# A change to a kernel

A Trainium2 kernel in Tile. Each change is traced through the code before it is run; then its result is given, and at the end why.

## The inputs

From the reference program:

~~~python
D_MODEL = 2048
BATCH = 1
SEQ = 256
DEPTH = 2
W_CONV = D_MODEL // 2
HEAD_DIM = 64
N_Q_HEADS = (D_MODEL // 2) // HEAD_DIM
N_KV_HEADS = N_Q_HEADS // 4
GQA_GROUP = N_Q_HEADS // N_KV_HEADS
W_ATT = N_Q_HEADS * HEAD_DIM
W_KV = N_KV_HEADS * HEAD_DIM
W_MIX = W_CONV + W_ATT
IN_SPLITS = [W_CONV, W_CONV, W_CONV, W_ATT, W_KV, W_KV, W_ATT]
W_IN = sum(IN_SPLITS)
CONV_WIDTH = 31
CONV_PAD = CONV_WIDTH // 2
WINDOW = 128
BLK = 128
NUM_BUCKETS = 32
MAX_DISTANCE = 128
PLE_DIM = 256
EPS = 1e-6
NEG = -1e30
N_MIXERS = 2
BLOCK = 128
NEG_INF = -1e30
RMS_EPS = 1e-6
FOX_HEAD_DIM = 64
FOX_HEADS = D_MODEL // FOX_HEAD_DIM
FOX_WIDTH = FOX_HEADS * FOX_HEAD_DIM
FOX_IN = 4 * FOX_WIDTH + FOX_HEADS
SWA_HEAD_DIM = 64
SWA_Q_HEADS = D_MODEL // SWA_HEAD_DIM
SWA_KV_HEADS = SWA_Q_HEADS // 8
SWA_GROUP = SWA_Q_HEADS // SWA_KV_HEADS
SWA_WINDOW = 128
SWA_WIDTH = SWA_Q_HEADS * SWA_HEAD_DIM
SWA_KV_WIDTH = SWA_KV_HEADS * SWA_HEAD_DIM
ROPE_THETA = 500000.0
def setup_inputs(seed=0):
    out = dict(first_inputs(seed))
    for name, value in second_inputs(seed + 1).items():
        if name != "x":
            out[name + "_2"] = value
    return out
def setup_inputs(seed=0):
    import zlib
    import numpy as np
    out = dict(_drawn_inputs(seed))
    spreads = {}
    factors = {'norm_g': 5.873,
     'conv_b': 4.519,
     'cln_g': 7.49,
     'cln_b': 8.0,
     'sink': 8.0,
     'pe_g': 4.456,
     'norm_g_2': 6.484,
     'swa_sinks_2': 35.066,
     'final_g_2': 7.501}
    for name, (base, spread) in spreads.items():
        noise = np.random.default_rng([zlib.crc32(name.encode()), seed]).standard_normal(out[name].shape)
        drawn = base * np.exp(spread * noise) if base else spread * noise
        out[name] = __import__('jax').numpy.asarray(drawn.astype(out[name].dtype))
    for name, factor in factors.items():
        out[name] = (out[name] * factor).astype(out[name].dtype)
    return out
~~~

## The kernel

This version passes the check below. Parts that the changes do not touch are left out, as marked.

~~~python
from contextlib import ExitStack
import numpy as np
import concourse.bass as bass
import concourse.tile as tile
from concourse import mybir
from concourse._compat import with_exitstack
from concourse.masks import make_identity
F32 = mybir.dt.float32
F32R = mybir.dt.float32r
AF = mybir.ActivationFunctionType
ALU = mybir.AluOpType
PSUM = bass.MemoryType.PSUM
DRAM = bass.MemoryType.DRAM
P = 128
T = 256
D = 2048
KC = D // P
NP = KC // 2
EPS = 1e-6
NEG = -1e30
TAPS = 31
PAD = TAPS // 2
AW = T + 2 * PAD
ROPE_HALF = 8
ROPE_THETA = 500000.0
CONV_PER_TICK = 4
WAIT_P, WAIT_V = 4, 2
@with_exitstack
def block_kernel(ctx: ExitStack, tc: tile.TileContext, I, out):
    nc = tc.nc
    V, A, G, PE = nc.vector, nc.scalar, nc.gpsimd, nc.tensor
    def pool(name, bufs, **kw):
        return ctx.enter_context(tc.tile_pool(name=name, bufs=bufs, **kw))
    cp = pool("const", 1)
    hp = pool("state", 1)
    opp = pool("operand", 1)
    wp = pool("weights", 1)
    ap_ = pool("attn", 1)
# ... lines 39 to 41 left out
    def work(name, shape=(P, 2, T)):
        return ap_.tile(list(shape), F32, tag=name, bufs=3 if name == "t" else 2, name=name)
    def mm_bank():
        return pp.tile([P, 2, T], F32, tag="mm", bufs=2, name="mm")
    def s_bank():
        return pp.tile([P, 2, T], F32, tag="s", bufs=2, name="s")
    def pt_bank():
        return pp.tile([P, 2, T], F32, tag="pt", bufs=2, name="pt")
    def o_bank():
        return pp.tile([P, 2, T], F32, tag="o", bufs=1, name="o")
    def cv_bank():
        return pp.tile([P, 2, T], F32, tag="cv", bufs=1, name="cv")
    def op_pair():
        hi = opp.tile([P, 2, T], F32R, tag="oh", bufs=12, name="oh")
        lo = opp.tile([P, 2, T], F32R, tag="ol", bufs=12, name="ol")
        return hi, lo
    background = []
    def start(gen, delay=0):
        background.append([delay, gen])
    def tick():
        for item in list(background):
            item[0] -= 1
            while item[0] <= 0:
                try:
                    item[0] = next(item[1])
                except StopIteration:
                    background.remove(item)
                    break
    def drain(gens=None):
        while any(gens is None or item[1] in gens for item in background):
            tick()
    h = [hp.tile([P, 2, T], F32, tag=f"h{j}", name=f"h{j}") for j in range(NP)]
    vec = cp.tile([P, 8, KC], F32, name="vec")
    cvec = cp.tile([P, 3, 2, 8], F32, name="cvec")
    sinkb = cp.tile([P, 2, 16], F32, name="sinkb")
    ssinkb = cp.tile([P, 32], F32, name="ssinkb")
    nsinkb = cp.tile([P, 2, 16], F32, name="nsinkb")
    nssinkb = cp.tile([P, 32], F32, name="nssinkb")
    bf = cp.tile([32, 1], F32, name="bf")
    mask = cp.tile([P, T], F32, name="mask")
    rbx = cp.tile([33, 16], F32, name="rbx")
    selr = cp.tile([P, 32], F32, name="selr")
    sel = cp.tile([P, 32], F32R, name="sel")
    ident = cp.tile([P, P], F32, name="ident")
    ones = cp.tile([P, 2], F32, name="ones")
    onesq = cp.tile([P, P], F32, name="onesq")
    cwh = cp.tile([P, 2, 8, TAPS], F32, name="cwh")
    chalf = cp.tile([P, 3, 2, 8], F32, name="chalf")
    peh = cp.tile([P, 2, KC], F32, name="peh")
    fgn = cp.tile([P, KC], F32, name="fgn")
    bd = dp.tile([16, 512], F32, name="bd")
    bdr = dp.tile([16, P, 512], F32, name="bdr")
    def load_h(js):
        for j in js:
            nc.sync.dma_start(out=h[j], in_=I["x"][:, 2 * j:2 * j + 2, :])
    def load_consts():
        nc.sync.dma_start(out=cvec, in_=I["cvec"])
        cw = work("t", (P, 2, 8, TAPS))
        nc.sync.dma_start(out=cw, in_=I["convw"])
        V.tensor_scalar(out=cwh, in0=cw, scalar1=0.5, scalar2=None, op0=ALU.mult)
        V.tensor_scalar(out=chalf, in0=cvec, scalar1=0.5, scalar2=None, op0=ALU.mult)
    def load_more_consts():
# ... lines 104 to 111 left out
        V.tensor_scalar(out=nsinkb, in0=sinkb, scalar1=-1.0, scalar2=None, op0=ALU.mult)
        V.tensor_scalar(out=nssinkb, in0=ssinkb, scalar1=-1.0, scalar2=None, op0=ALU.mult)
        V.tensor_scalar(out=peh, in0=vec[:, 2:4, :], scalar1=0.5, scalar2=None, op0=ALU.mult)
        V.tensor_tensor(out=fgn, in0=vec[:, 4, :], in1=vec[:, 5, :], op=ALU.mult)
        V.tensor_copy(out=sel, in_=selr)
        yield 2
        ps = o_bank()
        PE.matmul(out=ps[0:16].rearrange("p a t -> p (a t)"), lhsT=rbx, rhs=onehot,
                  start=True, stop=True)
        brow = work("t", (16, 512))
        V.tensor_copy(out=brow, in_=ps[0:16].rearrange("p a t -> p (a t)"))
        nc.sync.dma_start(out=bd, in_=brow)
        for g in range(4):
            yield 5
            nc.sync.dma_start(out=bdr[4 * g:4 * g + 4].rearrange("h p t -> p h t"),
                              in_=bd[None, 4 * g:4 * g + 4, :].broadcast_to([P, 4, 512]))
    def load_bias(g2):
        b = ap_.tile([P, 2, 3 * P], F32, tag="bias", bufs=2, name="bias")
        base = bdr[2 * g2:2 * g2 + 2]
        src = bass.AP(tensor=base.tensor, offset=base.offset + 127,
                      ap=[[511, P], [512 * P, 2], [1, 3 * P]])
        nc.sync.dma_start(out=b, in_=src)
        return b
    count = [0]
    early = {}
    def load_unit(src):
        raw = wp.tile([P, 1024], F32, tag="wraw", bufs=4, name="wraw")
        nc.sync.dma_start(out=raw, in_=src)
        return raw
    def unit(src, pool_every, key=None):
        raw = early.pop(key) if key in early else load_unit(src)
        hi = wp.tile([P, 1024], F32R, tag="whi", bufs=3, name="whi")
        lo = wp.tile([P, 1024], F32R, tag="wlo", bufs=3, name="wlo")
        A.copy(out=hi, in_=raw)
        count[0] += 1
        eng = G if pool_every and count[0] % pool_every == 0 else V
        eng.tensor_tensor(out=lo, in0=raw, in1=hi.bitcast(F32), op=ALU.subtract)
        return hi, lo
    def gemm_half(ps, w, chunk, a, kh, op, pool_every, first, last):
        hi, lo = unit(w[chunk, kh], pool_every, key=(w.tensor.name, w.offset, chunk, kh))
        for k in range(8):
            c = kh * 8 + k
            xh, xl = op[c // 2][0][:, c % 2, :], op[c // 2][1][:, c % 2, :]
            PE.matmul(out=ps[:, a, :], lhsT=hi[:, k * P:(k + 1) * P], rhs=xh,
                      start=(first and k == 0), stop=False)
            PE.matmul(out=ps[:, a, :], lhsT=hi[:, k * P:(k + 1) * P], rhs=xl,
                      start=False, stop=False)
        for k in range(8):
            c = kh * 8 + k
            xh = op[c // 2][0][:, c % 2, :]
            PE.matmul(out=ps[:, a, :], lhsT=lo[:, k * P:(k + 1) * P], rhs=xh,
                      start=False, stop=(last and k == 7))
        tick()
    def gemm_pair(w, pair, op, pool_every, khs=(0, 1)):
        ps = mm_bank()
        for a in range(2):
            for n, kh in enumerate(khs):
                gemm_half(ps, w, 2 * pair + a, a, kh, op, pool_every, n == 0, n == 1)
        return ps
    def gemm_two_pairs(w, pairs, op, pool_every, khs=(0, 1), before_second=None):
        ps = [mm_bank(), mm_bank()]
        order = [(0, 0, 0), (1, 0, 0), (0, 0, 1), (0, 1, 0), (0, 1, 1), (1, 0, 1), (1, 1, 0),
                 (1, 1, 1)]
        for i, (b, a, n) in enumerate(order):
            if n == 1 and before_second is not None:
                before_second()
                before_second = None
            gemm_half(ps[b], w, 2 * pairs[b] + a, a, khs[n], op, pool_every, n == 0, n == 1)
            if i == 4:
                yield ps[0]
        yield ps[1]
    def gemm_all(w, op, pool_every, khs=(0, 1), before_second=None, n=NP):
        yield from gemm_two_pairs(w, (0, 1), op, pool_every, khs, before_second)
        for j in range(2, n):
            yield gemm_pair(w, j, op, pool_every, khs)
    def gemm_tok(w, op, pool_every, second):
        pss = [mm_bank()[:, 0, :], second()[:, 0, :]]
        for u in range(4):
            hi, lo = unit(w[u], pool_every)
            for k in range(4):
                c = 4 * u + k
                for t in range(2):
                    xh = op[c // 2][0][:, c % 2, t * P:(t + 1) * P]
                    xl = op[c // 2][1][:, c % 2, t * P:(t + 1) * P]
                    wh, wl = hi[:, k * T:(k + 1) * T], lo[:, k * T:(k + 1) * T]
                    PE.matmul(out=pss[t], lhsT=xh, rhs=wh, start=(c == 0), stop=False)
                    PE.matmul(out=pss[t], lhsT=xl, rhs=wh, start=False, stop=False)
                    PE.matmul(out=pss[t], lhsT=xh, rhs=wl, start=False, stop=(c == KC - 1))
            tick()
        return pss
    def bc2(t):
        return t[:, None, :].broadcast_to([P, 2, T])
    def times_R(ps, R):
        z = work("z")
        V.tensor_tensor(out=z, in0=ps, in1=bc2(R), op=ALU.mult)
        return z
    def split_into(hi, lo, src, scale=None):
        if scale is None:
            A.copy(out=hi, in_=src)
            V.tensor_tensor(out=lo, in0=src, in1=hi.bitcast(F32), op=ALU.subtract)
        else:
            A.activation(out=hi, in_=src, func=AF.Copy, scale=scale)
            V.scalar_tensor_tensor(out=lo, in0=src, scalar=scale, in1=hi.bitcast(F32),
                                   op0=ALU.mult, op1=ALU.subtract)
    def split(src, scale=None):
        hi, lo = op_pair()
        split_into(hi, lo, src, scale)
        return hi, lo
    def scaled_split(src, gcols, on_dve=False):
        hi, lo = op_pair()
        for a in range(2):
# ... lines 223 to 232 left out
    class SumSq:
        def __init__(self, tag="acc"):
            self.tag, self.acc = tag, None
        def add(self, src, gcols=None):
            first = self.acc is None
            if first:
                self.acc = ap_.tile([P, 2, T], F32, tag=self.tag, bufs=1, name="acc")
                sq = self.acc
            else:
                sq = work("t")
            if gcols is None:
                A.activation(out=sq, in_=src, func=AF.Square)
            else:
                for a in range(2):
                    A.activation(out=sq[:, a, :], in_=src[:, a, :], func=AF.Square,
                                 scale=gcols[:, a:a + 1])
            if not first:
                V.tensor_tensor(out=self.acc, in0=self.acc, in1=sq, op=ALU.add)
        def fold(self):
            V.tensor_tensor(out=self.acc[:, 0, :], in0=self.acc[:, 0, :], in1=self.acc[:, 1, :],
                            op=ALU.add)
        def add_chunk(self, src):
            sq = work("t", (P, T))
            A.activation(out=sq, in_=src, func=AF.Square)
            V.tensor_tensor(out=self.acc[:, 0, :], in0=self.acc[:, 0, :], in1=sq, op=ALU.add)
        def token_sums(self):
            ps = o_bank()
            for t in range(2):
                PE.matmul(out=ps[:, 0, 2 * t:2 * t + 2], lhsT=self.acc[:, 0, t * P:(t + 1) * P],
                          rhs=ones, start=True, stop=True)
            return ps[:, 0, 0:4:2]
    def rsqrt_small(v, n):
        y = sp.tile([P, n], F32, tag="rs_y", bufs=4, name="rs_y")
        iv, iy = v.bitcast(mybir.dt.int32), y.bitcast(mybir.dt.int32)
        V.tensor_scalar(out=iy, in0=iv, scalar1=1, scalar2=None, op0=ALU.arith_shift_right)
        V.tensor_scalar(out=iy, in0=iy, scalar1=-1, scalar2=0x5F3759DF, op0=ALU.mult, op1=ALU.add)
        for _ in range(3):
            t1 = sp.tile([P, n], F32, tag="rs_t", bufs=4, name="rs_t")
            V.tensor_tensor(out=t1, in0=y, in1=y, op=ALU.mult)
            V.scalar_tensor_tensor(out=t1, in0=t1, scalar=-0.5, in1=v, op0=ALU.mult, op1=ALU.mult)
            y2 = sp.tile([P, n], F32, tag="rs_y", bufs=4, name="rs_y")
# ... lines 274 to 276 left out
    def mean_eps(ps, n, extra=None):
        v = sp.tile([P, 2], F32, tag="rs_v", bufs=2, name="rs_v")
        if extra is not None:
            u = sp.tile([P, 2], F32, tag="rs_u", bufs=2, name="rs_u")
            V.tensor_tensor(out=u, in0=ps, in1=extra, op=ALU.mult)
            ps = u
        V.tensor_scalar(out=v, in0=ps, scalar1=1.0 / n, scalar2=EPS, op0=ALU.mult, op1=ALU.add)
        return v
    def rows_psum(col):
        ps = o_bank()
        for t in range(2):
            PE.transpose(out=ps[:, 0, t * P:(t + 1) * P],
                         in_=col[:, t:t + 1].broadcast_to([P, P]), identity=ident)
        return ps[:, 0, :]
    def to_rows(col, R):
        A.copy(out=R, in_=rows_psum(col))
    def row_tile(name):
        return ap_.tile([P, T], F32, tag="R", bufs=4, name=name)
    def norm_gen(ss, n, box, wait=(1, 2)):
        ss.fold()
        yield wait[0]
        box[0] = rsqrt_small(mean_eps(ss.token_sums(), n), 2)
        yield wait[1]
        R = row_tile("R")
        to_rows(box[0], R)
        box[1] = R
    def silu2(ps, R, name):
        z = times_R(ps, R)
        t = work("t")
        A.activation(out=t, in_=z, func=AF.Tanh, scale=0.5)
        g = work(name)
        V.scalar_tensor_tensor(out=g, in0=t, scalar=1.0, in1=z, op0=ALU.add, op1=ALU.mult)
        return g
    vv = ap_.tile([P, 3584], F32R, tag="vv", name="vv")
    vg = vv[:, 0:2560].rearrange("p (k g s d) -> p k g s d", k=2, g=4, s=5)
    vf = vv.rearrange("p (b k c s d) -> p b k c s d", b=2, k=2, c=2, s=7)
    kdh = ap_.tile([P, 2, 4, T], F32R, tag="kdh", name="kdh")
    kdl = ap_.tile([P, 4, T], F32R, tag="kdl", name="kdl")
    def attend_gen(q, k_of, c, mask_of, keys, gate, dst, v_of,
                   sink=None, nsink=None, extra=None, norm_on_act=False):
        sc = [s_bank(), s_bank()]
        for qt in range(2):
            n = keys[qt]
            qs = slice(qt * P, (qt + 1) * P)
            for hh in range(2):
                PE.matmul(out=sc[hh][:, qt, 0:n], lhsT=q[:, 2 * c + hh, qs],
                          rhs=k_of(hh)[0][:, 0:n], start=True, stop=False)
            for hh in range(2):
                r = slice(64 * hh, 64 * hh + 64)
                PE.matmul(out=sc[hh][:, qt, 0:n], lhsT=q[r, 2 * c + hh, qs],
                          rhs=k_of(hh)[1][:, 0:n], start=False, stop=(extra is None))
            if extra is not None:
                for hh in range(2):
                    l, r = extra(hh)
                    PE.matmul(out=sc[hh][:, qt, 0:n], lhsT=l, rhs=r[:, 0:n], start=False, stop=True)
        pr = ap_.tile([P, 2, 2, T], F32, tag="pr", bufs=2, name="pr")
        mx = sp.tile([P, 2, 2], F32, tag="mx", bufs=2, name="mx")
        for hh in range(2):
            for qt in range(2):
                n = keys[qt]
                V.tensor_tensor_reduce(out=pr[:, hh, qt, 0:n], in0=sc[hh][:, qt, 0:n],
                                       in1=mask_of(hh, qt), scale=1.0, scalar=NEG, op0=ALU.add,
                                       op1=ALU.max, accum_out=mx[:, hh, qt:qt + 1])
        negm = sp.tile([P, 2, 2], F32, tag="negm", bufs=2, name="negm")
# ... lines 341 to 346 left out
        sm = sp.tile([P, 2, 2], F32, tag="sm", bufs=2, name="sm")
# ... lines 348 to 352 left out
        if sink is not None:
            es = sp.tile([P, 2, 2], F32, tag="es", bufs=2, name="es")
# ... lines 355 to 358 left out
        rd = sp.tile([P, 2, 2], F32, tag="rd", bufs=2, name="rd")
        V.reciprocal(out=rd, in_=sm)
        for hh in range(2):
            for qt in range(2):
                p, r = pr[:, hh, qt, 0:keys[qt]], rd[:, hh, qt:qt + 1]
                if norm_on_act:
                    A.activation(out=p, in_=p, func=AF.Copy, scale=r)
                else:
                    V.tensor_scalar(out=p, in0=p, scalar1=r, scalar2=None, op0=ALU.mult)
        yield WAIT_P
        pth, ptl = [], []
        for hh in range(2):
            ps = pt_bank()
            for kt in range(2):
                for qt in range(2):
                    if kt * P >= keys[qt]:
                        continue
                    PE.transpose(out=ps[:, kt, qt * P:(qt + 1) * P],
                                 in_=pr[:, hh, qt, kt * P:(kt + 1) * P], identity=ident)
            ph = ap_.tile([P, 2, T], F32R, tag="pth", bufs=2, name="pth")
            pl = ap_.tile([P, 2, T], F32R, tag="ptl", bufs=2, name="ptl")
            psf, phf, plf = (x.rearrange("p a t -> p (a t)") for x in (ps, ph, pl))
            spans = [(0, 512)] if keys[0] == T else [(0, 256), (384, 512)]
            for a, b in spans:
                A.copy(out=phf[:, a:b], in_=psf[:, a:b])
                V.tensor_tensor(out=plf[:, a:b], in0=psf[:, a:b], in1=phf[:, a:b].bitcast(F32),
                                op=ALU.subtract)
            pth.append(ph)
            ptl.append(pl)
        yield WAIT_V
        late = gate[0] is None
        while gate[0] is None:
            yield 1
        if late and c:
            yield 1
        gate_c = gate[0][:, c, :]
        o = o_bank()
        for hh in range(2):
            for kt in range(2):
                q0 = 0 if kt * P < keys[0] else P
                vhl, v0 = v_of(hh, kt)
                PE.matmul(out=o[:, hh, q0:], lhsT=vhl, rhs=pth[hh][:, kt, q0:],
                          start=(kt == 0), stop=False)
                PE.matmul(out=o[:, hh, q0:], lhsT=v0, rhs=ptl[hh][:, kt, q0:], start=False,
                          stop=(kt == 1))
        y = ap_.tile([P, T], F32, tag="y", bufs=2, name="y")
        for hh in range(2):
            r = slice(64 * hh, 64 * hh + 64)
            A.copy(out=y[r], in_=o[64 - 64 * hh:128 - 64 * hh, hh, :])
            V.tensor_tensor(out=y[r], in0=o[r, hh, :], in1=y[r], op=ALU.add)
        V.tensor_tensor(out=y, in0=y, in1=gate_c, op=ALU.mult)
        split_into(dst[0][:, c, :], dst[1][:, c, :], y, 0.5)
    def q_stack(src):
        q = ap_.tile([P, 4, T], F32R, tag="q", bufs=2, name="q")
        for hh in range(2):
            r = slice(64 * hh, 64 * hh + 64)
            o = slice(64 - 64 * hh, 128 - 64 * hh)
            A.activation(out=q[r, hh::2, :], in_=src[r], func=AF.Copy, scale=0.125)
            V.scalar_tensor_tensor(out=q[o, hh::2, :], in0=src[r], scalar=0.125,
                                   in1=q[r, hh::2, :].bitcast(F32), op0=ALU.mult,
                                   op1=ALU.subtract)
        return q
    def zero_v():
        G.memset(vv.bitcast(F32), 0.0)
    def kdup(ks):
        hi, lo = kdh[:, 0], kdl
        for s in range(2):
            r = slice(64 * s, 64 * s + 64)
            o = slice(64 - 64 * s, 128 - 64 * s)
            A.copy(out=hi[r, s::2, :], in_=ks[r])
            V.tensor_tensor(out=lo[r, s::2, :], in0=ks[r], in1=hi[r, s::2, :].bitcast(F32),
                            op=ALU.subtract)
            A.copy(out=hi[o, s::2, :], in_=ks[r])
            V.tensor_copy(out=lo[o, s::2, :], in_=lo[r, s::2, :].bitcast(F32))
    def k_gqa(g):
        return lambda hh: (kdh[:, 0, g, :], kdl[64 * hh:64 * hh + 64, g, :])
    def v_gqa(pss, rcol):
        for t in range(2):
            src = pss[t].rearrange("p (g d) -> p g d", g=4)
            for s in (1, 3):
                A.activation(out=vg[:, t, :, s, :], in_=src, func=AF.Copy, scale=rcol[:, t:t + 1])
            V.scalar_tensor_tensor(out=vg[:, t, :, 2, :], in0=src, scalar=rcol[:, t:t + 1],
                                   in1=vg[:, t, :, 1, :].bitcast(F32), op0=ALU.mult,
                                   op1=ALU.subtract)
    def v_gqa_op(g):
        def v_of(hh, kt):
            v = vg[:, kt, g].rearrange("p s d -> p (s d)")
            return v[:, 64 + 64 * hh:192 + 64 * hh], v[:, 192 - 192 * hh:320 - 192 * hh]
        return v_of
    def v_pair_op(b, c):
        def v_of(hh, kt):
            v = vf[:, b, kt, c].rearrange("p s d -> p (s d)")
            return v[:, 320 * hh:320 * hh + P], v[:, P + 64 * hh:256 + 64 * hh]
        return v_of
    class Next:
        def __init__(self, gcols, second=None):
            self.op, self.ss, self.gcols = [], SumSq("acc"), gcols
            self.second = second
            self.ss2 = SumSq("acc2") if second is not None else None
        def operand(self, j, on_dve=False):
            self.op.append(scaled_split(h[j], self.gcols[:, 2 * j:2 * j + 2], on_dve))
        def squares(self, j):
            self.ss.add(h[j])
            if self.second is not None:
                self.ss2.add(h[j], self.second[:, 2 * j:2 * j + 2])
        def __call__(self, j):
            self.operand(j)
            self.squares(j)
    def layer1(i, cur, nxt, PW=1, PO=3):
        w = I["w_in"][i]
        xop = cur.op
        VAL, GLU, AZ, Q, K, BZ = 0, 4, 8, 12, 16, 17
        apad = hp.tile([P, 8, AW], F32, tag="apad", name="apad")
        G.memset(apad[:, :, 0:PAD], 0.0)
        G.memset(apad[:, :, PAD + T:], 0.0)
        acc = [hp.tile([P, 2, T], F32, tag=f"ca{j}", name="ca") for j in range(4)]
        box = [None, None]
        if i:
            start(norm_gen(cur.ss, D, box))
        conv_ready = [0]
        def conv_gen():
            for j in range(4):
                while conv_ready[0] <= j:
                    yield 1
                cv = cv_bank()
                n = 0
                for tap in range(TAPS):
                    for a in range(2):
                        c = 2 * j + a
                        src = apad[:, c, tap:tap + T]
                        wt = cwh[:, i, c, tap:tap + 1]
                        if tap == 0:
                            V.tensor_scalar(out=cv[:, a, :], in0=src, scalar1=wt,
                                            scalar2=cvec[:, 0, i, c:c + 1], op0=ALU.mult,
                                            op1=ALU.add)
                        else:
                            V.scalar_tensor_tensor(out=cv[:, a, :], in0=src, scalar=wt,
                                                   in1=cv[:, a, :], op0=ALU.mult, op1=ALU.add)
                        n += 1
                        if n % CONV_PER_TICK == 0:
                            yield 1
                A.copy(out=acc[j], in_=cv)
            s = work("t")
            V.tensor_tensor(out=s, in0=acc[0], in1=acc[1], op=ALU.add)
            for j in range(2, 4):
                V.tensor_tensor(out=s, in0=s, in1=acc[j], op=ALU.add)
            yield 3
            ps = o_bank()
            for a in range(2):
                PE.matmul(out=ps[:, 0, :], lhsT=onesq, rhs=s[:, a, :], start=(a == 0),
                          stop=(a == 1))
            mu = row_tile("mu")
            A.activation(out=mu, in_=ps[:, 0, :], func=AF.Copy, scale=1.0 / 1024)
            lss = SumSq("acc2")
            for j in range(4):
                V.tensor_tensor(out=acc[j], in0=acc[j], in1=bc2(mu), op=ALU.subtract)
                lss.add(acc[j])
            lbox = [None, None]
            yield from norm_gen(lss, 1024, lbox, (3, 3))
            for j in range(4):
                V.tensor_tensor(out=acc[j], in0=acc[j], in1=bc2(lbox[1]), op=ALU.mult)
                t = work("t")
                for a in range(2):
                    c = 2 * j + a
                    A.activation(out=t[:, a, :], in_=acc[j][:, a, :], func=AF.Tanh,
                                 scale=chalf[:, 1, i, c:c + 1], bias=chalf[:, 2, i, c:c + 1])
                    V.tensor_scalar(out=acc[j][:, a, :], in0=acc[j][:, a, :],
                                    scalar1=cvec[:, 1, i, c:c + 1], scalar2=cvec[:, 2, i, c:c + 1],
                                    op0=ALU.mult, op1=ALU.add)
                V.scalar_tensor_tensor(out=acc[j], in0=t, scalar=1.0, in1=acc[j], op0=ALU.add,
                                       op1=ALU.mult)
                yield 1
        def conv_in(j, first=False):
            if first:
                pg, pv = None, None
                for ps in gemm_two_pairs(w, (GLU + j, VAL + j), xop, PW,
                                         before_second=lambda: None):
                    if pg is None:
                        pg = ps
                        if box[1] is None and not i:
                            pass
                        z = times_R(pg, box[1])
                        t = work("t")
                        A.activation(out=t, in_=z, func=AF.Tanh, scale=0.5)
                    else:
                        pv = ps
            else:
                pg = gemm_pair(w, GLU + j, xop, PW)
                z = times_R(pg, box[1])
                t = work("t")
                A.activation(out=t, in_=z, func=AF.Tanh, scale=0.5)
                pv = gemm_pair(w, VAL + j, xop, PW)
            z2 = times_R(pv, box[1])
            V.scalar_tensor_tensor(out=apad[:, 2 * j:2 * j + 2, PAD:PAD + T], in0=t, scalar=1.0,
                                   in1=z2, op0=ALU.add, op1=ALU.mult)
            conv_ready[0] = j + 1
        ybs, agens = [], []
        def attend(j):
            bias = [load_bias(2 * j), load_bias(2 * j + 1)]
            q = q_stack(times_R(gemm_pair(w, Q + j, xop, PW), box[1]))
            gate = [None]
            dst = op_pair()
            for c in range(2):
                hd = 4 * j + 2 * c
                b = bias[c]
                g = attend_gen(q, k_gqa(j), c,
                               lambda hh, qt, b=b: b[:, hh, P - P * qt:P - P * qt + T], (T, T),
                               gate, dst, v_gqa_op(j), sink=sinkb[:, i, hd:hd + 2],
                               nsink=nsinkb[:, i, hd:hd + 2], norm_on_act=True)
                start(g, 2 + 2 * c)
                agens.append(g)
            gate[0] = silu2(gemm_pair(w, BZ + j, xop, PW), box[1], "gate")
            ybs.append(dst)
        ea = [None]
        e = [None] * NP
        ess = SumSq("acc2")
        pq = [None]
        def ple_units(us, bank):
            if pq[0] is None:
                z = work("z")
                nc.sync.dma_start(out=z, in_=I["p"][i])
                pq[0] = ap_.tile([P, 4, T], F32R, tag="q", bufs=2, name="pq")
                split_into(pq[0][:, 0:2, :], pq[0][:, 2:4, :], z)
                yield 3
            ph, pl = pq[0][:, 0:2, :], pq[0][:, 2:4, :]
            for u in us:
                hi, lo = unit(I["w_pe"][i, u], PW)
                hi = hi.rearrange("p (k n) -> p k n", k=2)
                lo = lo.rearrange("p (k n) -> p k n", k=2)
                for b in range(2):
                    ps = bank()
                    for a in range(2):
                        cs = slice((2 * b + a) * P, (2 * b + a + 1) * P)
                        for k in range(2):
                            PE.matmul(out=ps[:, a, :], lhsT=hi[:, k, cs], rhs=ph[:, k, :],
                                      start=(k == 0), stop=False)
                            PE.matmul(out=ps[:, a, :], lhsT=hi[:, k, cs], rhs=pl[:, k, :],
                                      start=False, stop=False)
                            PE.matmul(out=ps[:, a, :], lhsT=lo[:, k, cs], rhs=ph[:, k, :],
                                      start=False, stop=(k == 1))
                    j = 2 * u + b
                    V.tensor_copy(out=e[j], in_=ps)
                    ess.add(ps)
                    yield 1
        def ple_late():
            yield from ple_units((2, 3), cv_bank)
            eb = [None, None]
            yield from norm_gen(ess, D, eb)
            for j in range(NP):
                for a in range(2):
                    V.scalar_tensor_tensor(out=e[j][:, a, :], in0=e[j][:, a, :],
                                           scalar=peh[:, i, 2 * j + a:2 * j + a + 1], in1=eb[1],
                                           op0=ALU.mult, op1=ALU.mult)
                yield 1
        if i == 0:
            gl = [None]
            def first_norm():
                for j in range(NP):
                    cur.squares(j)
                yield 1
                load_consts()
                yield from norm_gen(cur.ss, D, box, (2, 1))
                start(load_more_consts())
            start(first_norm())
        conv_in(0, first=True)
        cg = conv_gen()
        start(cg)
        kdup(times_R(gemm_pair(w, K, xop, PW), box[1]))
        v_gqa(gemm_tok(I["w_v"][i], xop, PW, s_bank), box[0])
        conv_in(1)
        attend(0)
        conv_in(2)
        conv_in(3)
        attend(1)
        attend(2)
        attend(3)
        for j in range(4):
            g = silu2(gemm_pair(w, AZ + j, xop, PW), box[1], "gate")
            if j == 0:
                g0 = g
                continue
            if j == 1:
                drain([cg])
                V.tensor_tensor(out=acc[0], in0=g0, in1=acc[0], op=ALU.mult)
                et = hp.tile([P, 4, 2, T], F32, tag="apad", name="ea")
                e[0:4] = [et[:, k] for k in range(4)]
                pg = ple_units((0, 1), cv_bank)
                start(pg, 1)
            V.tensor_tensor(out=acc[j], in0=g, in1=acc[j], op=ALU.mult)
        drain(agens + [pg])
        yas = [split(acc[j], 0.25) for j in range(4)]
        e[4:8] = [hp.tile([P, 2, T], F32, tag=f"ca{j}", name="eb") for j in range(4)]
        yop = yas + ybs
        pl = ple_late()
        start(pl, 3)
        pop = []
        for j, ps in enumerate(gemm_all(I["w_out"][i], yop, PO, khs=(1, 0))):
            V.tensor_tensor(out=h[j], in0=ps, in1=h[j], op=ALU.add)
            pop.append(split(h[j]))
        drain([pl])
        for j, ps in enumerate(gemm_all(I["w_pg"][i], pop, PO)):
            t = work("t")
            A.activation(out=t, in_=ps, func=AF.Tanh, scale=0.5)
            V.scalar_tensor_tensor(out=t, in0=t, scalar=1.0, in1=e[j], op0=ALU.add, op1=ALU.mult)
            V.tensor_tensor(out=h[j], in0=h[j], in1=t, op=ALU.add)
            nxt(j)
    ctx.enter_context(tc.manual_schedule(engines={mybir.EngineType.PE}))
    nc.sync.dma_start(out=vec, in_=I["vec"])
    wn = I["w_in"][0]
    load_h([0])
    early[(wn.tensor.name, wn.offset, 8, 0)] = load_unit(wn[8, 0])
    load_h([1, 2, 3])
    early[(wn.tensor.name, wn.offset, 0, 0)] = load_unit(wn[0, 0])
    load_h([4, 5, 6, 7])
    make_identity(nc, ident)
# ... lines 674 to 677 left out
    n0 = Next(vec[:, 0, :])
    for j in range(NP):
        n0.operand(j, on_dve=(j % 2 == 1))
    n1 = Next(vec[:, 1, :])
    layer1(0, n0, n1)
    n2 = Next(fgn, vec[:, 4, :])
    layer1(1, n1, n2)
    CK = (P, T)
    causal = lambda hh, qt: mask[:, P:T] if qt == 0 else mask
    PW, PO = 2, 3
    def y_pairs():
        eh = hp.tile([P, 4, 2, T], F32R, tag="apad", name="yh")
        return [op_pair() if j < 4 else
                (eh[:, j - 4], hp.tile([P, 2, T], F32R, tag=f"ca{j - 4}", name="yl"))
                for j in range(NP)]
    xop = n2.op
    R1 = row_tile("R1")
    R = row_tile("R")
    rcol = sp.tile([P, 2], F32, tag="rcol", name="rcol")
    def fox_norm():
        n2.ss.fold()
        n2.ss2.fold()
        yield 2
        c1 = rsqrt_small(mean_eps(n2.ss.token_sums(), D), 2)
        c1sq = sp.tile([P, 2], F32, tag="c1sq", name="c1sq")
        V.tensor_tensor(out=c1sq, in0=c1, in1=c1, op=ALU.mult)
        c2 = rsqrt_small(mean_eps(n2.ss2.token_sums(), D, extra=c1sq), 2)
        V.tensor_tensor(out=rcol, in0=c1, in1=c2, op=ALU.mult)
        yield 2
        to_rows(rcol, R)
        to_rows(c1, R1)
        zero_v()
    cneg = ap_.tile([P, T], F32R, tag="bias", bufs=2, name="cneg")
    def forget_gates():
        fraw = wp.tile([P, 1024], F32, tag="wraw", bufs=4, name="wraw")
        nc.sync.dma_start(out=fraw[:, 0:512], in_=I["w_f"])
        V.memset(fraw[:, 512:608], 0.0)
        fhi = wp.tile([P, 1024], F32R, tag="whi", bufs=3, name="whi")
        flo = wp.tile([P, 1024], F32R, tag="wlo", bufs=3, name="wlo")
        A.copy(out=fhi[:, 0:608], in_=fraw[:, 0:608])
        V.tensor_tensor(out=flo[:, 0:608], in0=fraw[:, 0:608], in1=fhi[:, 0:608].bitcast(F32),
                        op=ALU.subtract)
# ... lines 720 to 727 left out
        V.tensor_tensor(out=fz, in0=fp[0:32, 0, :], in1=R[0:32, :], op=ALU.mult)
        V.tensor_scalar(out=fz, in0=fz, scalar1=bf[:, 0:1], scalar2=None, op0=ALU.add)
# ... lines 730 to 733 left out
        V.tensor_scalar(out=fz, in0=fz, scalar1=0.0, scalar2=None, op0=ALU.min)
        V.tensor_tensor(out=fa, in0=fa, in1=fz, op=ALU.subtract)
        cur, nxt = fa, fz
# ... lines 737 to 749 left out
    def k_split(ps, b):
        ks = times_R(ps, R)
        kh, kl = kdh[:, b], kdl[:, 2 * b:2 * b + 2, :]
        for hh in range(2):
            r = slice(64 * hh, 64 * hh + 64)
            o = slice(64 - 64 * hh, 128 - 64 * hh)
            A.copy(out=kh[r, hh::2, :], in_=ks[r])
            V.tensor_tensor(out=kl[r], in0=ks[r], in1=kh[r, hh::2, :].bitcast(F32),
                            op=ALU.subtract)
            A.copy(out=kh[o, hh::2, :], in_=ks[r])
        return kh, kl
    for j in range(NP):
        b = j % 2
        if j == 0:
            qk = gemm_two_pairs(w, (0, 8), xop, PW)
            q = q_stack(times_R(next(qk), R))
            kh, kl = k_split(next(qk), b)
        else:
            q = q_stack(times_R(gemm_pair(w, j, xop, PW), R))
            kh, kl = k_split(gemm_pair(w, 8 + j, xop, PW), b)
        if j == 0:
            forget_gates()
        gate = [None]
        for c in range(2):
            hd = 4 * j + 2 * c
            k_of = lambda hh, c=c, kh=kh, kl=kl: (kh[:, 2 * c + hh, :],
                                                  kl[64 * hh:64 * hh + 64, c, :])
            start(attend_gen(q, k_of, c, causal, CK, gate, yop[j], v_pair_op(b, c),
                             extra=lambda hh, hd=hd: (
                                 sel[64 * hh:64 * hh + 64, hd + hh:hd + hh + 1]
                                 .broadcast_to([64, P]), cneg[64 * hh:64 * hh + 64])),
                  (2 if j else 4) + 2 * c)
        pss = gemm_tok(I["w_foxv"][j], xop, PW, cv_bank)
        for t in range(2):
            for c in range(2):
                src = pss[t].rearrange("p (c h d) -> p c h d", c=2, h=2)[:, c]
                dh, dl, dh2 = (vf[:, b, t, c, x::4, :] for x in range(3))
                A.activation(out=dh, in_=src, func=AF.Copy, scale=rcol[:, t:t + 1])
                V.scalar_tensor_tensor(out=dl, in0=src, scalar=rcol[:, t:t + 1],
                                       in1=dh.bitcast(F32), op0=ALU.mult, op1=ALU.subtract)
                V.tensor_copy(out=dh2, in_=dh.bitcast(F32))
        gate[0] = silu2(gemm_pair(w, 16 + j, xop, PW), R, "gate")
        for a in range(2):
            V.scalar_tensor_tensor(out=h[j][:, a, :], in0=h[j][:, a, :],
                                   scalar=vec[:, 4, 2 * j + a:2 * j + a + 1], in1=R1,
                                   op0=ALU.mult, op1=ALU.mult)
    n3 = Next(vec[:, 6, :])
    for j, ps in enumerate(gemm_all(I["w_fox_out"], yop, PO, before_second=drain)):
        V.tensor_tensor(out=h[j], in0=ps, in1=h[j], op=ALU.add)
        n3(j)
    xop = n3.op
    box = [None, None]
    ropec = ap_.tile([P, T], F32, tag="bias", bufs=2, name="ropec")
    ropes = ap_.tile([P, T], F32, tag="bias", bufs=2, name="ropes")
# ... lines 804 to 806 left out
    def swa_norm():
        yield from norm_gen(n3.ss, D, box)
        V.tensor_tensor(out=ropec, in0=ropec, in1=box[1], op=ALU.mult)
        V.tensor_tensor(out=ropes, in0=ropes, in1=box[1], op=ALU.mult)
        zero_v()
    start(swa_norm())
    shuf = list(range(8, 16)) + list(range(0, 8)) + list(range(16, 32))
    def rope(ps):
        sh = work("t")
        V.stream_shuffle(out=sh, in_=ps, mask=shuf)
        z = work("z")
        V.tensor_tensor(out=z, in0=ps, in1=bc2(ropec), op=ALU.mult)
        V.tensor_tensor(out=sh, in0=sh, in1=bc2(ropes), op=ALU.mult)
        V.tensor_tensor(out=z, in0=z, in1=sh, op=ALU.add)
        return z
# ... lines 822 to 828 left out
    def swa_attend(j, q, delay):
        for c in range(2):
            hd = 4 * j + 2 * c
            start(attend_gen(q, k_gqa(j // 2), c, causal, CK, gates[j], yop[j],
                             v_gqa_op(j // 2), sink=ssinkb[:, hd:hd + 2],
                             nsink=nssinkb[:, hd:hd + 2]), delay + 2 * c)
    def swa_q(j):
        return q_stack(rope(gemm_pair(w, j, xop, PW)))
    def swa_gate(j):
        gates[j][0] = silu2(gemm_pair(w, 9 + j, xop, PW), box[1], "gate")
# ... lines 839 to 848 left out
    def final_scale(c):
        A.activation(out=h[c // 2][:, c % 2, :], in_=h[c // 2][:, c % 2, :], func=AF.Copy,
                     scale=vec[:, 7, c:c + 1])
    w = I["w_swa_out"]
    for j, ps in enumerate(gemm_all(w, yop, PO, before_second=drain, n=NP - 1)):
        V.tensor_tensor(out=h[j], in0=ps, in1=h[j], op=ALU.add)
# ... lines 855 to 859 left out
        ps, hl = mm_bank(), h[NP - 1][:, a, :]
        for kh in range(2):
            gemm_half(ps, w, KC - 2 + a, a, kh, yop, PO, kh == 0, kh == 1)
        V.tensor_tensor(out=hl, in0=ps[:, a, :], in1=hl, op=ALU.add)
        fss.add_chunk(hl)
        final_scale(KC - 2 + a)
    ps = rows_psum(rsqrt_small(mean_eps(fss.token_sums(), D), 2))
    for j in range(NP):
        V.tensor_tensor(out=h[j], in0=h[j], in1=bc2(ps), op=ALU.mult)
# ... lines 869 to 894 left out
def _chunks(w):
    n = w.shape[1] // P
    return np.ascontiguousarray(
        w.reshape(2, 8, P, n, P).transpose(3, 0, 2, 1, 4).reshape(n, 2, P, 8 * P))
def _wide(w):
    n = w.shape[1] // T
    return np.ascontiguousarray(
        w.reshape(4, 4, P, n, T).transpose(3, 0, 2, 1, 4).reshape(n, 4, P, 4 * T))
def _cols(v):
    v = v.reshape(*v.shape[:-1], v.shape[-1] // P, P)
    return np.ascontiguousarray(np.moveaxis(v, -1, 0))
def kernel(**inputs):
# ... lines 907 to 942 left out
    for name, v in arr.items():
        v = np.ascontiguousarray(v)
        arrays[f"in_{name}"] = v
        ins[name] = nc.dram_tensor(f"in_{name}", v.shape, mybir.dt.from_np(v.dtype),
                                   kind="ExternalInput").ap()
    out = nc.dram_tensor("out_0", (P, KC, T), F32, kind="ExternalOutput").ap()
# ... lines 949 to 954 left out
~~~

## The check

Each version is built for the chip and then run in the instruction-level simulator with its race detector on. The run must end, and the outputs must be finite and agree with the reference within bounds. A version can fail by a data race, a semaphore race, a deadlock, NaN or inf, wrong values, a read of memory that it has not written, or a refusal by the build. The simulator fills memory that was never written with NaN and refuses most reads of bytes that still belong to an earlier tile. Tile gives a tile its slot at its first write; tiles of one tag take their slots in the order in which the code first writes them, while other ready work may be reordered; a deadlock over slots is found when the kernel is built.

## Change 1, to the kernel above

~~~diff
--- before.py
+++ after.py
@@ -67,8 +67,9 @@
                 except StopIteration:
                     background.remove(item)
                     break
-    def drain(gens=None):
-        while any(gens is None or item[1] in gens for item in background):
+    def drain(gens=None, until=lambda: False):
+        while (not until() and
+               any(gens is None or item[1] in gens for item in background)):
             tick()
     h = [hp.tile([P, 2, T], F32, tag=f"h{j}", name=f"h{j}") for j in range(NP)]
     vec = cp.tile([P, 8, KC], F32, name="vec")
@@ -132,23 +133,24 @@
                       ap=[[511, P], [512 * P, 2], [1, 3 * P]])
         nc.sync.dma_start(out=b, in_=src)
         return b
-    count = [0]
+    share = [0.0]
     early = {}
     def load_unit(src):
         raw = wp.tile([P, 1024], F32, tag="wraw", bufs=4, name="wraw")
         nc.sync.dma_start(out=raw, in_=src)
         return raw
-    def unit(src, pool_every, key=None):
+    def unit(src, on_pool, key=None):
         raw = early.pop(key) if key in early else load_unit(src)
         hi = wp.tile([P, 1024], F32R, tag="whi", bufs=3, name="whi")
         lo = wp.tile([P, 1024], F32R, tag="wlo", bufs=3, name="wlo")
         A.copy(out=hi, in_=raw)
-        count[0] += 1
-        eng = G if pool_every and count[0] % pool_every == 0 else V
+        share[0] += on_pool
+        eng = G if share[0] >= 0.999 else V
+        share[0] -= share[0] >= 0.999
         eng.tensor_tensor(out=lo, in0=raw, in1=hi.bitcast(F32), op=ALU.subtract)
         return hi, lo
-    def gemm_half(ps, w, chunk, a, kh, op, pool_every, first, last):
-        hi, lo = unit(w[chunk, kh], pool_every, key=(w.tensor.name, w.offset, chunk, kh))
+    def gemm_half(ps, w, chunk, a, kh, op, on_pool, first, last):
+        hi, lo = unit(w[chunk, kh], on_pool, key=(w.tensor.name, w.offset, chunk, kh))
         for k in range(8):
             c = kh * 8 + k
             xh, xl = op[c // 2][0][:, c % 2, :], op[c // 2][1][:, c % 2, :]
@@ -162,13 +164,13 @@
             PE.matmul(out=ps[:, a, :], lhsT=lo[:, k * P:(k + 1) * P], rhs=xh,
                       start=False, stop=(last and k == 7))
         tick()
-    def gemm_pair(w, pair, op, pool_every, khs=(0, 1)):
+    def gemm_pair(w, pair, op, on_pool, khs=(0, 1)):
         ps = mm_bank()
         for a in range(2):
             for n, kh in enumerate(khs):
-                gemm_half(ps, w, 2 * pair + a, a, kh, op, pool_every, n == 0, n == 1)
+                gemm_half(ps, w, 2 * pair + a, a, kh, op, on_pool, n == 0, n == 1)
         return ps
-    def gemm_two_pairs(w, pairs, op, pool_every, khs=(0, 1), before_second=None):
+    def gemm_two_pairs(w, pairs, op, on_pool, khs=(0, 1), before_second=None):
         ps = [mm_bank(), mm_bank()]
         order = [(0, 0, 0), (1, 0, 0), (0, 0, 1), (0, 1, 0), (0, 1, 1), (1, 0, 1), (1, 1, 0),
                  (1, 1, 1)]
@@ -176,18 +178,18 @@
             if n == 1 and before_second is not None:
                 before_second()
                 before_second = None
-            gemm_half(ps[b], w, 2 * pairs[b] + a, a, khs[n], op, pool_every, n == 0, n == 1)
+            gemm_half(ps[b], w, 2 * pairs[b] + a, a, khs[n], op, on_pool, n == 0, n == 1)
             if i == 4:
                 yield ps[0]
         yield ps[1]
-    def gemm_all(w, op, pool_every, khs=(0, 1), before_second=None, n=NP):
-        yield from gemm_two_pairs(w, (0, 1), op, pool_every, khs, before_second)
+    def gemm_all(w, op, on_pool, khs=(0, 1), before_second=None, n=NP):
+        yield from gemm_two_pairs(w, (0, 1), op, on_pool, khs, before_second)
         for j in range(2, n):
-            yield gemm_pair(w, j, op, pool_every, khs)
-    def gemm_tok(w, op, pool_every, second):
+            yield gemm_pair(w, j, op, on_pool, khs)
+    def gemm_tok(w, op, on_pool, second):
         pss = [mm_bank()[:, 0, :], second()[:, 0, :]]
         for u in range(4):
-            hi, lo = unit(w[u], pool_every)
+            hi, lo = unit(w[u], on_pool)
             for k in range(4):
                 c = 4 * u + k
                 for t in range(2):
@@ -300,11 +302,11 @@
         R = row_tile("R")
         to_rows(box[0], R)
         box[1] = R
-    def silu2(ps, R, name):
+    def silu2(ps, R, name, g=None):
         z = times_R(ps, R)
         t = work("t")
         A.activation(out=t, in_=z, func=AF.Tanh, scale=0.5)
-        g = work(name)
+        g = work(name) if g is None else g
         V.scalar_tensor_tensor(out=g, in0=t, scalar=1.0, in1=z, op0=ALU.add, op1=ALU.mult)
         return g
     vv = ap_.tile([P, 3584], F32R, tag="vv", name="vv")
@@ -386,12 +388,6 @@
             pth.append(ph)
             ptl.append(pl)
         yield WAIT_V
-        late = gate[0] is None
-        while gate[0] is None:
-            yield 1
-        if late and c:
-            yield 1
-        gate_c = gate[0][:, c, :]
         o = o_bank()
         for hh in range(2):
             for kt in range(2):
@@ -406,7 +402,9 @@
             r = slice(64 * hh, 64 * hh + 64)
             A.copy(out=y[r], in_=o[64 - 64 * hh:128 - 64 * hh, hh, :])
             V.tensor_tensor(out=y[r], in0=o[r, hh, :], in1=y[r], op=ALU.add)
-        V.tensor_tensor(out=y, in0=y, in1=gate_c, op=ALU.mult)
+        while gate[0] is None:
+            yield 1
+        V.tensor_tensor(out=y, in0=y, in1=gate[0][:, c, :], op=ALU.mult)
         split_into(dst[0][:, c, :], dst[1][:, c, :], y, 0.5)
     def q_stack(src):
         q = ap_.tile([P, 4, T], F32R, tag="q", bufs=2, name="q")
@@ -464,7 +462,7 @@
         def __call__(self, j):
             self.operand(j)
             self.squares(j)
-    def layer1(i, cur, nxt, PW=1, PO=3):
+    def layer1(i, cur, nxt, PW=1.0, PO=0.333):
         w = I["w_in"][i]
         xop = cur.op
         VAL, GLU, AZ, Q, K, BZ = 0, 4, 8, 12, 16, 17
@@ -498,6 +496,9 @@
                         if n % CONV_PER_TICK == 0:
                             yield 1
                 A.copy(out=acc[j], in_=cv)
+            et = hp.tile([P, 4, 2, T], F32, tag="apad", name="ea")
+            e[0:4] = [et[:, k] for k in range(4)]
+            start(pe0, 2)
             s = work("t")
             V.tensor_tensor(out=s, in0=acc[0], in1=acc[1], op=ALU.add)
             for j in range(2, 4):
@@ -509,10 +510,11 @@
                           stop=(a == 1))
             mu = row_tile("mu")
             A.activation(out=mu, in_=ps[:, 0, :], func=AF.Copy, scale=1.0 / 1024)
-            lss = SumSq("acc2")
+            lss = SumSq()
             for j in range(4):
                 V.tensor_tensor(out=acc[j], in0=acc[j], in1=bc2(mu), op=ALU.subtract)
                 lss.add(acc[j])
+                yield 1
             lbox = [None, None]
             yield from norm_gen(lss, 1024, lbox, (3, 3))
             for j in range(4):
@@ -527,6 +529,10 @@
                                     op0=ALU.mult, op1=ALU.add)
                 V.scalar_tensor_tensor(out=acc[j], in0=t, scalar=1.0, in1=acc[j], op0=ALU.add,
                                        op1=ALU.mult)
+                while azs[j] is None:
+                    yield 1
+                V.tensor_tensor(out=acc[j], in0=azs[j], in1=acc[j], op=ALU.mult)
+                used[0] += 1
                 yield 1
         def conv_in(j, first=False):
             if first:
@@ -569,11 +575,13 @@
                 agens.append(g)
             gate[0] = silu2(gemm_pair(w, BZ + j, xop, PW), box[1], "gate")
             ybs.append(dst)
-        ea = [None]
+        azs, used = [None] * 4, [0]
         e = [None] * NP
         ess = SumSq("acc2")
         pq = [None]
         def ple_units(us, bank):
+            while len(ybs) < 4:
+                yield 1
             if pq[0] is None:
                 z = work("z")
                 nc.sync.dma_start(out=z, in_=I["p"][i])
@@ -610,8 +618,8 @@
                                            scalar=peh[:, i, 2 * j + a:2 * j + a + 1], in1=eb[1],
                                            op0=ALU.mult, op1=ALU.mult)
                 yield 1
+        pe0 = ple_units((0, 1), cv_bank)
         if i == 0:
-            gl = [None]
             def first_norm():
                 for j in range(NP):
                     cur.squares(j)
@@ -633,19 +641,13 @@
         attend(2)
         attend(3)
         for j in range(4):
-            g = silu2(gemm_pair(w, AZ + j, xop, PW), box[1], "gate")
-            if j == 0:
-                g0 = g
-                continue
+            ps = gemm_pair(w, AZ + j, xop, PW)
             if j == 1:
-                drain([cg])
-                V.tensor_tensor(out=acc[0], in0=g0, in1=acc[0], op=ALU.mult)
-                et = hp.tile([P, 4, 2, T], F32, tag="apad", name="ea")
-                e[0:4] = [et[:, k] for k in range(4)]
-                pg = ple_units((0, 1), cv_bank)
-                start(pg, 1)
-            V.tensor_tensor(out=acc[j], in0=g, in1=acc[j], op=ALU.mult)
-        drain(agens + [pg])
+                drain(agens)
+            elif j == 2:
+                drain([cg], lambda: used[0] >= 2)
+            azs[j] = silu2(ps, box[1], "gate")
+        drain(agens + [cg, pe0])
         yas = [split(acc[j], 0.25) for j in range(4)]
         e[4:8] = [hp.tile([P, 2, T], F32, tag=f"ca{j}", name="eb") for j in range(4)]
         yop = yas + ybs
@@ -684,7 +686,7 @@
     layer1(1, n1, n2)
     CK = (P, T)
     causal = lambda hh, qt: mask[:, P:T] if qt == 0 else mask
-    PW, PO = 2, 3
+    PW, PO = 0.5, 0.333
     def y_pairs():
         eh = hp.tile([P, 4, 2, T], F32R, tag="apad", name="yh")
         return [op_pair() if j < 4 else
@@ -778,7 +780,7 @@
                              extra=lambda hh, hd=hd: (
                                  sel[64 * hh:64 * hh + 64, hd + hh:hd + hh + 1]
                                  .broadcast_to([64, P]), cneg[64 * hh:64 * hh + 64])),
-                  (2 if j else 4) + 2 * c)
+                  (2 if j else 4) - (j == NP - 1) + 2 * c)
         pss = gemm_tok(I["w_foxv"][j], xop, PW, cv_bank)
         for t in range(2):
             for c in range(2):
~~~

### Trace

1. Hunks in order.
- `drain` gains `until`.
- `count` becomes `share`, and `pool_every` becomes `on_pool` through `unit` and the gemms (tags wraw, whi, wlo).
- `silu2` gains `g=None`.
- `attend_gen` moves the gate wait from before `o_bank()` to after the `y` add (tags o, y, gate).
- `layer1` defaults become 1.0 and 0.333.
- `conv_gen` makes `et` (tag apad), starts `pe0`, moves `lss` from tag acc2 to acc, yields per chunk, waits on `azs[j]` and multiplies.
- `azs` and `used` are added, and `ple_units` waits for four `ybs`.
- The AZ loop gets new drains.
- The outer PW and PO become 0.5 and 0.333.
- The last fox pair starts one tick earlier.

2. `share`. With 1.0 the sum reaches 1.0, `eng` is G, and `share[0] -= True` returns it to 0. With 0.5 every second unit goes to G. With 0.333 the sums are 0.333, 0.666 and about 0.999; rounding decides between the third and fourth unit, and either engine computes the same subtraction. The operands are SBUF on both sides, so G is legal. All printed callers pass the argument by position. `silu2` with g None still takes `work(name)`. Closed.

3. Does an o matmul now read V before it is written? The old gate wait also held the o matmuls until after the V work. Fox, j = 7: the delay is 2 - 1 + 0 = 1, so the scores are emitted at tick 1, the transposes at 1 + 4 = 5, and the o matmuls at 5 + 2 = 7. `gemm_tok` ticks four times, and the `vf` writes are emitted after tick 4, before the gate gemm's ticks 5 to 8. So o at tick 7 follows the writes. For c = 1 it is tick 9. A middle pair has delay 2, giving tick 8; pair 0 has delay 4, giving tick 10. Any yield in the unseen lines of `attend_gen` could only delay o further. In `layer1`, `v_gqa` is emitted before any `attend`. Closed by 7 > 4.

4. Can the later gate wait block slots? After the add, the o bank has had all its reads emitted, so the one o slot is free while the generator waits. What is held is `y`, with two slots. In fox, y of (7, 0) waits from tick 7 until the gate is set after tick 8; y of (6, 1) is before it, and its gate is already set, and y of (7, 1) comes at tick 9. In `layer1` the gate is set four ticks after the start, before o at tick 8. The SWA scheduling loop is left out (lines 839 to 848), so its order of V, gates and starts cannot be checked; no guess is made.

5. `conv_gen` and apad. `et` is created after the last tap of j = 3 is emitted, and its first write is `V.tensor_copy(out=e[j], in_=ps)` in `pe0`. All readers of the old apad precede it in the code. `e`, `azs`, `used` and `pe0` are bound before `start(cg)`. `start` inside `tick` appends to `background` while the loop walks a copy, so `pe0` first counts down on the next tick. The cv bank: conv's last read, `A.copy(out=acc[j], in_=cv)`, is emitted before `pe0` takes a bank. Closed.

6. Could `s` (tag t, 3 slots) be caught behind `pe0`'s squares? Let `s` be written in tick T. `cg` yields 3, so the `onesq` matmuls come in T + 3. `pe0` with delay 2 runs first at T + 2; its first pass sets up `pq` and yields 3, so its first PE work is at T + 5 or later. The AZ loop adds one t per four ticks. No PE instruction ahead of the `onesq` matmul needs a t that waits for `s`. No cycle there.

7. Tags acc and acc2. `ess` is now live while `lss` is, which would clash in one-slot acc2; `lss = SumSq()` uses acc. Who else holds acc? `cur.ss` is last read by `token_sums` in the norm that made `box`, long before. `nxt.ss` first writes acc in the w_pg loop, after `drain(agens + [cg, pe0])`, so `lss` is finished. `ess` is last read in `ple_late`, drained before `nxt(j)` can write acc2 for `n2`. The order holds in both layers.

8. Gate slots (2). The tile order is attend 2, attend 3, az0, az1, az2, az3.
- az0 takes attend 2's slot. Attend 2's generators reach o at ticks 8 and 10 after their start; BZ 2, Q 3 and BZ 3 give 12, so they are emitted.
- az1 takes attend 3's slot, and `drain(agens)` precedes `azs[1]`. It ends because all four gates are set.
- az2 takes az0's slot, and `drain([cg], lambda: used[0] >= 2)` precedes it. `cg` needs `azs[0]` and `azs[1]`, both set, so `used` reaches 2.
- az3 takes az1's slot, whose reader was emitted with `used` = 2.

In the last drain `azs[2]` and `azs[3]` are set, so `cg` ends.

9. Can a drain spin? `pe0` waits only for `len(ybs) == 4`, true after `attend(3)`; earlier polls yield 1. It is in `background` before `cg` can end, so the final drain covers it. `ple_late` passes the new test at once, with `pq` already made. `pq` (tag q) follows attend 3's q, and takes attend 2's slot, whose score matmuls were emitted at ticks 2 and 4. Closed.

10. Values. acc[j] is still the scaled SiLU of the convolution times the AZ gate, now once in `conv_gen` for all four j; the old products are removed, so none is applied twice. `yas` splits after the drain that includes `cg`. e[0:4] come from units (0, 1) before `ple_late` scales them, and e[4:8] replace the ca tiles after the splits. The result is unchanged.

11. Operands: the new multiply is one SBUF tensor by another on V, and no new PSUM bank or pool tag appears. Tile orders the accesses by their emission. The Trainium skill says two engines on one PSUM bank collide; the cv and o hand-overs here are dependences through the same tags, so they are ordered.

12. Weighing. No fault was met. The riskiest new access is the o matmul reading `vf` without the gate wait; `yield WAIT_P` and `yield WAIT_V` put it at tick 7, after the four ticks of `gemm_tok`. Next is the two-slot gate, closed by `drain([cg], lambda: used[0] >= 2)`. The remaining doubt is the SWA loop that is left out. The forecast is that the version passes.

Verdict before the run: it passes the check (chance of passing: 83 in 100).

### Result

The version passed the check.

## Why change 1 passed

A near version deadlocked:

~~~text
DeadlockException: Deadlock detected!
Tile bias_8111 (needed by I-8112, InstDMACopy from kernel.py::133) is waiting for a slot of tag 'bias' (without tag= or offset=, a tile's tag is its name) of pool 'attn' (bufs=2); all of that tag's slots are held by bias_7119, bias_7121.
Tile apad_6262 (needed by I-6263, InstMemset from kernel.py::469) is waiting for a slot of tag 'apad' (without tag= or offset=, a tile's tag is its name) of pool 'state' (bufs=1); all of that tag's slots are held by ea_3222.
Tile acc_3512 (needed by I-3513, InstActivation from kernel.py::245) is waiting for a slot of tag 'acc2' of pool 'attn' (bufs=1); all of that tag's slots are held by acc_3369.
[cut]
~~~

From that version to this one:

~~~diff
--- before.py
+++ after.py
@@ -68,6 +68,7 @@
                     background.remove(item)
                     break
-    def drain(gens=None):
-        while any(gens is None or item[1] in gens for item in background):
+    def drain(gens=None, until=lambda: False):
+        while (not until() and
+               any(gens is None or item[1] in gens for item in background)):
             tick()
     h = [hp.tile([P, 2, T], F32, tag=f"h{j}", name=f"h{j}") for j in range(NP)]
@@ -510,5 +511,5 @@
             mu = row_tile("mu")
             A.activation(out=mu, in_=ps[:, 0, :], func=AF.Copy, scale=1.0 / 1024)
-            lss = SumSq("acc2")
+            lss = SumSq()
             for j in range(4):
                 V.tensor_tensor(out=acc[j], in0=acc[j], in1=bc2(mu), op=ALU.subtract)
@@ -532,4 +533,5 @@
                     yield 1
                 V.tensor_tensor(out=acc[j], in0=azs[j], in1=acc[j], op=ALU.mult)
+                used[0] += 1
                 yield 1
         def conv_in(j, first=False):
@@ -574,9 +576,11 @@
             gate[0] = silu2(gemm_pair(w, BZ + j, xop, PW), box[1], "gate")
             ybs.append(dst)
-        azs = [None] * 4
+        azs, used = [None] * 4, [0]
         e = [None] * NP
         ess = SumSq("acc2")
         pq = [None]
         def ple_units(us, bank):
+            while len(ybs) < 4:
+                yield 1
             if pq[0] is None:
                 z = work("z")
@@ -637,8 +641,11 @@
         attend(2)
         attend(3)
-        early_z = ap_.tile([P, 2, 2, T], F32, tag="pr", bufs=2, name="early_z")
         for j in range(4):
-            azs[j] = silu2(gemm_pair(w, AZ + j, xop, PW), box[1], "gate",
-                           early_z[:, j] if j < 2 else None)
+            ps = gemm_pair(w, AZ + j, xop, PW)
+            if j == 1:
+                drain(agens)
+            elif j == 2:
+                drain([cg], lambda: used[0] >= 2)
+            azs[j] = silu2(ps, box[1], "gate")
         drain(agens + [cg, pe0])
         yas = [split(acc[j], 0.25) for j in range(4)]
~~~

The place most likely to break is the one-slot tag acc2. The change starts `pe0` when the convolution ends, so `ess = SumSq("acc2")` now fills while the layer-norm sum is still live. `lss = SumSq()` moves that sum to acc. There the earlier holder has been read by `token_sums`, and the next one writes only after `drain(agens + [cg, pe0])`. In the old kernel `drain([cg])` stood before `pg` started, so both sums could share acc2.

The near version kept `lss = SumSq("acc2")`. Its message shows acc_3512 waiting for acc2, held by acc_3369, at an InstActivation.

The likely pair is `ess` waiting on `lss`. By the code, with T the tick in which `s` is written, `lss` first writes at T+3 and `ess` at T+5, since `pe0` of the near version has no poll. `ess.add(ps)` must finish before the single cv bank is free. The next ple matmuls need that bank, and the matmul that releases `lss` is emitted behind them on PE, which `manual_schedule` covers. That closes the cycle.

The bias and apad entries carry later ids and are likely downstream. The deciding rule, one slot shared by two overlapping lifetimes, comes from the message and the code. Restoring acc2 alone in this version was not run.

On a chip. No chip run of this version is shown, and a pass in the simulator leaves that open.

The trace in hindsight. Step 7 decided it: it named the clash in one-slot acc2, the move to acc, and who holds acc before and after. It did not follow the cycle through the cv bank and PE order, which comes from the code; of that cycle the printed part of the message shows only the wait on acc2. Recounted: o at ticks 7 and 9 for the last fox pair against four `gemm_tok` ticks, and 8 and 10 against 12 for attend 2, both hold, assuming no yields in the left-out `attend_gen` lines. Step 4 left the SWA loop open because its lines are left out; the pass settles that for the simulator.

To carry over. When a change starts one generator before another has ended, list every bufs=1 tag that both write, and check whether the first holder's last read is queued on PE behind work that needs the second.
